# A change to a kernel

A Trainium2 kernel in Tile. Each change is traced through the code before it is run; then its result is given, and at the end why.

## The inputs

From the reference program:

~~~python
D_MODEL = 1024
BATCH = 1
SEQ = 256
DEPTH = 1
GRID_W = 64
CTX_LEN = 256
RET_HEADS = 8
RET_QK_DIM = 128
RET_V_DIM = 256
RET_QK = RET_HEADS * RET_QK_DIM
RET_V = RET_HEADS * RET_V_DIM
RET_CHUNK = 128
ROPE_BASE = 10000.0
CONV_DIM = D_MODEL
CONV_WIDTH = 31
N_BRANCHES = 2
N_GROUPS = 4
EXPERTS_PER_GROUP = 8
N_EXPERTS = N_GROUPS * EXPERTS_PER_GROUP
EXPERT_TOP_K = 2
EXPERT_FF = 512
LN_EPS = 1e-5
ALPHA = (2.0 * DEPTH) ** 0.25
BETA = (8.0 * DEPTH) ** -0.25
Q_OFF = 0
K_OFF = Q_OFF + RET_QK
V_OFF = K_OFF + RET_QK
G_OFF = V_OFF + RET_V
GLU_OFF = G_OFF + RET_V
GATE_OFF = GLU_OFF + 2 * CONV_DIM
IN_COLS = GATE_OFF + N_BRANCHES * D_MODEL
kernel_name = 'hybrid_retention_conformer_hmoe_block'
~~~

The reference program's inputs, by name, type and shape:

~~~text
x: float32 [1, 256, 1024]
c: float32 [1, 1024]
ctx: float32 [1, 256, 1024]
c_ctx: float32 [1024]
w_ada: float32 [1, 1024, 6144]
b_ada: float32 [1, 6144]
w_in: float32 [1, 1024, 10240]
b_in: float32 [1, 10240]
ret_decay_fwd: float32 [1, 8]
ret_decay_bwd: float32 [1, 8]
w_ret_out: float32 [1, 2048, 1024]
conv_dw: float32 [1, 31, 1024]
conv_dw_b: float32 [1, 1024]
conv_ln_g: float32 [1, 1024]
conv_ln_b: float32 [1, 1024]
w_conv_out: float32 [1, 1024, 1024]
b_conv_out: float32 [1, 1024]
w_mix_out: float32 [1, 1024, 1024]
b_mix_out: float32 [1, 1024]
ln1_g: float32 [1, 1024]
ln1_b: float32 [1, 1024]
w_router_grp: float32 [1, 1024, 4]
b_router_grp: float32 [1, 4]
w_router_exp: float32 [1, 1024, 32]
b_router_exp: float32 [1, 32]
w_exp_gate: float32 [1, 32, 1024, 512]
w_exp_up: float32 [1, 32, 1024, 512]
w_exp_down: float32 [1, 32, 512, 1024]
ln2_g: float32 [1, 1024]
ln2_b: float32 [1, 1024]
~~~

## The kernel

This version passes the check below. Parts that the changes do not touch are left out, as marked.

~~~python
import numpy as np
from contextlib import ExitStack
import concourse.bass as bass
import concourse.tile as tile
from concourse import mybir
from concourse._compat import with_exitstack
F32 = mybir.dt.float32
BF16 = mybir.dt.bfloat16
F32R = mybir.dt.float32r
I32 = mybir.dt.int32
AF = mybir.ActivationFunctionType
ALU = mybir.AluOpType
AX = mybir.AxisListType
PSUM = bass.MemoryType.PSUM
D = 1024
NT = 256
P = 128
K_OFF, V_OFF, G_OFF, GLU_OFF, GATE_OFF = 1024, 2048, 4096, 6144, 8192
TAPS = 31
PAD = 15
NE = 32
CAP = 64
ALPHA = 2.0 ** 0.25
# ... lines 24 to 39 stand in the diff
@with_exitstack
def tile_block(ctx, tc, a, out):
    nc = tc.nc
    V, S, G, T = nc.vector, nc.scalar, nc.gpsimd, nc.tensor
    sb = ctx.enter_context(tc.tile_pool(name="sb", bufs=1))
    dr = ctx.enter_context(tc.tile_pool(name="dr", bufs=1, space=bass.MemoryType.DRAM))
# ... lines 46 to 53 stand in the diff
        return sb.tile(list(shape), F32, tag="T1", name=name, bufs=BUFS["T1"])
    def small(shape, name, dt=F32):
        return sb.tile([P] + list(shape), dt, name=name)
    def acc(name, shape=(P, 512)):
        return pp.tile(list(shape), F32, tag="acc", name=name, bufs=5)
    def misc(name, shape=(P, 512)):
        return pp.tile(list(shape), F32, tag="misc", name=name, bufs=3)
    def load(dst, src):
        nc.sync.dma_start(dst, src)
    def gload(dst, src):
        nc.gpsimd.dma_start(dst, src)
    def bcast(dst, src, n):
# ... lines 66 to 78 stand in the diff
        T.matmul(ps, st[0], mv[1], start=False, stop=False)
        T.matmul(ps, st[1], mv[0], start=False, stop=stop)
    def keep_clock(n):
        ps = misc(f"clk{len(clk)}")
        clk.append(ps)
        for _ in range(n):
            T.matmul(ps[:, 0:P], ident, onef, start=True, stop=True)
    clk = []
    def proj_t(ps, wq, act, nk=8):
        for k in range(nk):
            mm3(ps, (wq[0][:, k, :], wq[1][:, k, :]), (act[0][:, k, :], act[1][:, k, :]),
                k == 0, k == nk - 1)
    def rstd_ops(dst, var, ve, t, scale=1.0):
        ops = [lambda: V.tensor_scalar(ve, var, scale, EPS, op0=ALU.mult, op1=ALU.add),
               lambda: V.tensor_scalar(dst.bitcast(I32), ve.bitcast(I32), -0.5, float(0x5F3759DF),
                                       op0=ALU.mult, op1=ALU.add)]
        for _ in range(3):
            ops += [lambda: V.scalar_tensor_tensor(t, dst, -0.5, dst, op0=ALU.mult, op1=ALU.mult),
# ... lines 97 to 111 left out
        V.tensor_scalar(ve, var, EPS, None, op0=ALU.add)
# ... lines 113 to 117 left out
        V.scalar_tensor_tensor(dst, t, 1.5, dst, op0=ALU.add, op1=ALU.mult)
# ... lines 119 to 121 left out
    class Slice:
        def __init__(self, src, name):
            self.src, self.name, self.q = src, name, None
        def emit(self):
            if self.q is not None:
                return
            src = self.src()
            _, n1, n2 = src.shape
            q = big("Q8", [P, 2, n1, n2], self.name, F32R)
            S.activation(q[:, 0], src, AF.Copy)
            V.tensor_sub(q[:, 1], src, q[:, 0].bitcast(F32))
            self.q = (q[:, 0], q[:, 1])
    def lazy(fn, *args):
        box = []
        def get():
            if not box:
                box.append(fn(*args))
            return box[0]
        return get
    def step(mm, post=None, w=None, taps=0, wall=False):
        steps.append((mm, post, w, taps, wall))
    def pop_conv(n):
        for _ in range(min(n, len(conv_ops))):
# ... lines 145 to 152 left out
        for i, (mm, post, w, n, wall) in enumerate(steps):
# ... lines 154 to 171 left out
    ident = sb.tile([P, P], F32, name="ident")
    G.iota(ident, pattern=[[1, P]], base=0, channel_multiplier=-1, allow_small_or_imprecise_dtypes=True)
    tri = sb.tile([P, P], BF16, name="tri")
    V.tensor_scalar(tri, ident, 0.0, None, op0=ALU.is_gt)
    V.tensor_scalar(ident, ident, 0.0, None, op0=ALU.is_equal)
    V.scalar_tensor_tensor(tri, ident, float(BIG), tri, op0=ALU.mult, op1=ALU.add)
    oneh = sb.tile([P, P], BF16, name="oneh")
    G.memset(oneh, 1.0)
    oner = sb.tile([P, P], F32R, name="oner")
    V.tensor_scalar(oner, ident, 0.0, 1.0, op0=ALU.mult, op1=ALU.add)
    onef = oner.bitcast(F32)
    zero = sb.tile([1, P], F32R, name="zero")
    V.tensor_scalar(zero, onef[0:1], 0.0, None, op0=ALU.mult)
    slot = sb.tile([P, CAP], F32, name="slot")
    G.iota(slot, pattern=[[1, CAP]], base=BIG, channel_multiplier=0, allow_small_or_imprecise_dtypes=True)
    before = sb.tile([P, 8, 8], F32, name="before")
    G.iota(before, pattern=[[-1, 8], [1, 8]], base=0, channel_multiplier=0, allow_small_or_imprecise_dtypes=True)
    V.tensor_scalar(before, before, 0.0, None, op0=ALU.is_gt)
    enum = sb.tile([P, NE], F32, name="enum")
    G.iota(enum, pattern=[[1, NE]], base=0, channel_multiplier=0, allow_small_or_imprecise_dtypes=True)
    zp = sb.tile([P, 8, NT + 2 * PAD], F32, tag="zp", name="zp", bufs=1)
    G.memset(zp[:, :, 0:PAD], 0.0)
    G.memset(zp[:, :, PAD + NT:], 0.0)
    zc = zp[:, :, 0:NT]
# ... lines 196 to 203 stand in the diff
        V.tensor_scalar(l2, l1, 1.0, None, op0=ALU.add)
        V.tensor_scalar(l3, l2, -1.0, None, op0=ALU.add)
        V.tensor_sub(l1, l1, l3)
        V.reciprocal(l3, l2)
        V.tensor_mul(l1, l1, l3)
        S.activation(l2, l2, AF.Ln)
        V.tensor_add(l1, l1, l2)
        V.scalar_tensor_tensor(lg, lgx, 0.0, l1, op0=ALU.min, op1=ALU.subtract)
    pcol = sb.tile([P, 64], F32, name="pcol")
# ... lines 213 to 242 stand in the diff
            u = row1(f"{name}{k}")
            S.activation(dst[0][:, k, :], src[:, k, :], AF.Identity, scale=sc, bias=sh)
            if r:
                S.activation(u, src[:, k, :], AF.Identity, scale=sc, bias=sh)
# ... lines 247 to 323 stand in the diff
        ac = {}
        def first(ct):
            ac[ct] = slab[:, 4 + ct % 2]
            V.tensor_scalar(ac[ct], zp[:, ct, 1:1 + NT], taps[:, ct, 1:2], pcol[:, 32 + ct:33 + ct],
                            op0=ALU.mult, op1=ALU.add)
        def tap_(j, ct):
            dst = ac[ct] if j else zp[:, ct, 0:NT]
            V.scalar_tensor_tensor(dst, zp[:, ct, j:j + NT], taps[:, ct, j:j + 1], ac[ct],
                                   op0=ALU.mult, op1=ALU.add)
        pair = (c0, c0 + 1)
        conv_ops.extend(lambda ct=ct: first(ct) for ct in pair)
        for j in list(range(2, TAPS)) + [0]:
            conv_ops.extend(lambda j=j, ct=ct: tap_(j, ct) for ct in pair)
# ... lines 337 to 367 stand in the diff
                sg = row1(f"sgz{ct}")
                S.activation(sg, ps[:, 1, :], AF.Sigmoid, bias=bcol[:, 56 + ct:57 + ct])
                V.scalar_tensor_tensor(zp[:, ct, PAD:PAD + NT], ps[:, 0, :], bcol[:, 48 + ct:49 + ct], sg,
                                       op0=ALU.add, op1=ALU.mult)
# ... lines 372 to 389 stand in the diff
        for _ in range(n):
# ... lines 391 to 443 stand in the diff
                   allow_small_or_imprecise_dtypes=True)
    def distances2(_):
        V.tensor_scalar(dist[:, 0:2], dist[:, 0:2], 0.0, None, op0=ALU.max)
    qks, vs, srs, dps, rTs = {}, {}, {}, {}, {}
    def rope_out(dst, ps, bcl, name):
        t = row1(name)
        S.activation(dst, ps, AF.Identity, bias=bcol[:, bcl:bcl + 1])
        S.activation(t[0:64], ps[64:128], AF.Identity, bias=bcol[64:128, bcl:bcl + 1])
        S.activation(t[64:128], ps[0:64], AF.Identity, bias=bcol[0:64, bcl:bcl + 1])
        V.tensor_mul(dst, dst, rope[:, 0])
        V.tensor_mul(t, t, rope[:, 1])
        V.tensor_add(dst, dst, t)
# ... lines 456 to 462 stand in the diff
                qks[p] = big("X8", [P, 2, 3, NT], f"qk{p}")
            box["ps"] = acc(f"kp{h}", (P, 2, NT))
            proj_t(box["ps"][:, 0], q, ulat)
            proj_t(box["ps"][:, 1], q, uctx)
        def post():
            rope_out(qks[p][:, hh, 0], box["ps"][:, 0], 8 + h, f"rk{h}")
            S.activation(qks[p][:, hh, 1], box["ps"][:, 1], AF.Identity, bias=bcol[:, 8 + h:9 + h])
        step(mm, post, Slice(lambda: kw[p]()[:, :, hh * P:(hh + 1) * P], f"qwk{h}"), NTAP[1])
    kw, qw, qbox = {}, {}, {}
# ... lines 472 to 478 stand in the diff
            proj_t(qbox[p][:, hh], q, ulat)
        def post():
            if hh == 1:
                for i in range(2):
                    rope_out(qks[p][:, i, 2], qbox[p][:, i], 2 * p + i, f"rq{2 * p + i}")
# ... lines 484 to 490 stand in the diff
                i = 2 * (len(nbias) % 2)
                nbias.append(name)
                box["b"] = slab[:, i:i + 2].rearrange("p i n -> p (i n)")
                bcast(box["b"], a["b_in"][0, c0:c0 + 512], 512)
                box["ps"] = [acc(f"{name}p{i}") for i in range(len(acts))]
            for i, (act, t0) in enumerate(acts):
                for kk in range(2):
                    k = 2 * kq + kk
                    mm3(box["ps"][i], (act[0][:, k, t0:t0 + P], act[1][:, k, t0:t0 + P]),
                        (wq[0][:, kk, :], wq[1][:, kk, :]), k == 0, k == 7)
        def post():
            for i in range(len(acts)):
                emit(i, box["ps"][i], box["b"])
        for kq in range(4):
            step(lambda q, kq=kq: mm(kq, q), post if kq == 3 else None,
                 Slice(lambda kq=kq: ws[kq // 2]()[:, 2 * (kq % 2):2 * (kq % 2) + 2, :], f"{name}q{kq}"), ntap)
            yield
    def proj_v(p):
        def emit(i, ps, b):
            if i == 0:
                vs[p] = big("X8", [P, 4, 512], f"v{p}")
            V.tensor_add(vs[p][:, i], ps, b)
        return proj_n(V_OFF + 512 * p, [(ulat, 0), (ulat, P), (uctx, 0), (uctx, P)], emit, f"v{p}", NTAP[3])
    def proj_g(p):
        def emit(i, ps, b):
            if i == 0:
                srs[p] = big("Y8", [P, 2, 2, 512], f"sr{p}")
            V.tensor_add(srs[p][:, 0, i], ps, b)
            S.activation(srs[p][:, 0, i], srs[p][:, 0, i], AF.Silu)
# ... lines 520 to 536 left out
    def decay(pos_, p):
        return call(pos_, step, lambda _: decay_a(p)) + call(pos_ + 1, step, lambda _: decay_b(p))
    def scores(h):
        p, hh = divmod(h, 2)
        box = {}
        def mm(_):
            for s in range(2):
                ps = box[s] = misc(f"sc{h}_{s}", (P, 2, NT))
                for mt in range(2):
                    T.matmul(ps[:, mt], qks[p][:, hh, s, mt * P:(mt + 1) * P], qks[p][:, hh, 2],
                             start=True, stop=True)
        def post():
# ... lines 549 to 553 left out
    def retain(p):
        box = {}
        def mm(_):
            for hh in range(2):
                po = box[hh] = misc(f"o{2 * p + hh}", (P, 2, NT))
                for t in range(2):
                    for mt in range(4):
                        T.matmul(po[:, t], dps[2 * p + hh][:, 1, mt, t * P:(t + 1) * P],
                                 vs[p][:, mt, hh * NT:(hh + 1) * NT], start=(mt == 0), stop=(mt == 3))
            if p == 3:
                conv_var()
        def post():
# ... lines 566 to 601 left out
    def ret_t(p, c2):
        box = {}
        def mm(_):
            if c2 == 0:
                rTs[p] = big("Y8", [P, 2, 4, NT], f"rT{p}", F32R)
            ps = box["ps"] = misc(f"rt{p}_{c2}", (P, 2, NT))
            for cc in range(2):
                for t in range(2):
                    T.transpose(ps[:, cc, t * P:(t + 1) * P],
                                srs[p][:, 1, t, (2 * c2 + cc) * P:(2 * c2 + cc + 1) * P], ident)
        def post():
            rT, ps = rTs[p], box["ps"]
            S.activation(rT[:, 0, 2 * c2:2 * c2 + 2], ps, AF.Copy)
# ... lines 615 to 621 stand in the diff
            def mm(q, i=i, box=box):
                rT = rTs[p]
                ps = box["ps"] = acc(f"ya{p}_{i}", (P, 2, NT))
                for cc in range(2):
                    proj_t(ps[:, cc], (q[0][:, :, cc * P:(cc + 1) * P], q[1][:, :, cc * P:(cc + 1) * P]),
                           (rT[:, 0], rT[:, 1]), 4)
            def post(i=i, box=box):
                if p == 0:
                    V.tensor_copy(yaT[:, 2 * i:2 * i + 2], box["ps"])
                else:
                    V.tensor_add(yaT[:, 2 * i:2 * i + 2], yaT[:, 2 * i:2 * i + 2], box["ps"])
            step(mm, post, Slice(lambda ch=ch, c2=c2: ws[ch]()[:, :, 256 * c2:256 * c2 + 256], f"qro{p}_{i}"), NTAP[5])
# ... lines 634 to 636 left out
    V.tensor_reduce(sel, ident.rearrange("p (a b) -> p b a", b=32)[:, 0:1], op=ALU.add, axis=AX.X)
    V.tensor_add(sel, sel, ident[:, 33:34])
    def ada_rest(cb):
        box = {}
# ... lines 641 to 647 stand in the diff
                for j in range(4):
                    k = 4 * r + j
                    T.matmul(ps[32 * j:32 * j + 32, :], pcol[:, k:k + 32], box[r][:, j, :],
                             start=(r == 0), stop=(r == 1))
            row = box["row"] = b2("adr")
            S.activation(row, ps, AF.Copy)
            gload(row[33:34], a["b_ada"][:, 512 * cb:512 * cb + 512])
        def total():
            ps = misc(f"adb{cb}")
            T.matmul(ps[0:1], sel, box["row"], start=True, stop=True)
            box["sum"] = b2("ads", 1)
            S.activation(box["sum"], ps[0:1], AF.Copy)
        def store():
            gload(arow[cb - 4:cb - 3], box["sum"])
# ... lines 662 to 681 left out
        T.matmul(mu, onef, csum, start=True, stop=True)
# ... lines 683 to 692 left out
    def conv_rstd():
# ... lines 694 to 701 left out
        return rstd_ops(crs, nbox["var"], ve, t, 1.0 / D)[0:2] + [newton]
    def conv_norm(E, k0):
        return lambda _: E.tensor_mul(zc[:, k0:k0 + 4], zc[:, k0:k0 + 4],
                                      nbox["rs"][:, None, :].to_broadcast([P, 4, NT]))
    def conv_act(ct):
        def go(_):
            if ct == 0:
                nbox["z"] = (big("U8", [P, 8, NT], "zh", F32R), big("U8", [P, 8, NT], "zl", F32R))
            zT = nbox["z"]
            z = row1(f"zs{ct}")
            S.activation(z, zc[:, ct], AF.Silu, scale=pcol[:, 40 + ct:41 + ct], bias=pcol[:, 48 + ct:49 + ct])
            S.activation(zT[0][:, ct], z, AF.Copy)
            V.tensor_sub(zT[1][:, ct], z, zT[0][:, ct].bitcast(F32))
        return go
    gw_, sg_ = {}, {}
    ybox = {}
# ... lines 718 to 724 stand in the diff
            box["ps"] = acc(f"gt{i}_{ct}")
            proj_t(box["ps"][:, 0:NT], q, ulat)
        def post():
            if ct % 4 == 0 and i == 0:
                if ct:
                    y_split(ct - 1)
                sg_[ct // 4] = big("X8", [P, 2, 4, NT], f"sg{ct}")
            S.activation(sg_[ct // 4][:, i, ct % 4], box["ps"][:, 0:NT], AF.Sigmoid,
                         bias=bcol[:, 64 + 8 * i + ct:65 + 8 * i + ct])
        step(mm, post, Slice(lambda: gw_[i, hb]()[:, :, cs], f"qg{i}_{ct}"))
# ... lines 735 to 741 stand in the diff
            box["ps"] = acc(f"yb{ct}")
            proj_t(box["ps"][:, 0:NT], q, nbox["z"])
        def post():
            if ct == 0:
                ybox["y"] = (big("X8", [P, 8, NT], "yh", F32R), big("X8", [P, 8, NT], "yl", F32R))
            sa, y = sg_[ct // 4][:, 0, ct % 4], sg_[ct // 4][:, 1, ct % 4]
            V.scalar_tensor_tensor(y, box["ps"][:, 0:NT], pcol[:, 56 + ct:57 + ct], y, op0=ALU.add, op1=ALU.mult)
# ... lines 749 to 751 left out
        step(mm, post, Slice(lambda: gw_["c", hb]()[:, :, cs], f"qco{ct}"))
    def y_split(ct):
        y = sg_[ct // 4][:, 1, ct % 4]
        S.activation(ybox["y"][0][:, ct], y, AF.Copy)
# ... lines 756 to 821 left out
    first = ["S8", "X8"] + ["Y8"] * 4 + ["zp", "U8"] + body + ["Y8"]
    cyc = ["S8", "X8"] + ["Y8"] * 3 + body[1:] + ["Y8"]
    slots = first + ["S8", "X8"] + ["Y8"] * 4 + ["U8"] + body[1:] + ["Y8"]
    while len(slots) < NCYC:
        slots += ["S8", "X8"] + ["Y8"] * 4 + body[1:] + ["Y8"]
    while len(slots) < 6 * NE - 24:
        slots += cyc
    while len(slots) < 6 * NE:
        slots += ["S8", "X8"] + body + ["Y8"]
    wts = {}
    plan = []
    for e0 in range(0, NE, 2):
        for e in (e0, e0 + 1):
            for nm in ("gate", "up"):
                plan += [(e, nm, r) for r in range(2)]
        if e0 == 0:
            plan = [(0, "gate", 1), (0, "up", 1), (1, "gate", 1), (1, "up", 1),
# ... lines 839 to 848 stand in the diff
            e, nm, r = plan[i]
            t = sb.tile([P, 4, 512], F32, tag=slots[i], name=f"w{nm}{e}_{r}", bufs=BUFS.get(slots[i], 1))
            if nm != "down":
                load(t, a[f"w_exp_{nm}"][0, e, 512 * r:512 * r + 512].rearrange("(p k) f -> p k f", p=P))
            elif e < NE - 2:
# ... lines 854 to 865 stand in the diff
    step(distances2)
    weave([one(proj_k, 1), one(proj_q, 0), one(proj_q, 1), proj_v(0), proj_g(0)], decay(4, 0))
    for p in range(3):
        h = 2 * p
        weave([one(proj_k, h + 2), one(proj_k, h + 3), one(proj_q, h + 2), one(proj_q, h + 3),
               proj_v(p + 1), proj_g(p + 1), ret_out(p)],
              call(1, scores, h), call(2, scores, h + 1), call(4, retain_all, p),
              call(6, ret_t, p, 0), call(7, ret_t, p, 1), decay(5, p + 1))
# ... lines 874 to 876 left out
    weave([one(gate, 0, 0), one(gate, 0, 1), one(gate, 1, 0), one(gate, 1, 1),
           one(gate, 0, 2), one(gate, 0, 3), one(gate, 1, 2), one(gate, 1, 3), ret_out(3)],
          call(1, scores, 6), call(2, scores, 7), call(4, lambda: last.append(retain(3))), call(QPOS, step, lambda _: last[0]()),
          call(TPOS, ret_t, 3, 0), call(TPOS + 1, ret_t, 3, 1), call(7, step, lambda _: load_to(2)), call(NL[0], step, lambda _: load_to(NL[1])), *norm, *act)
    step(gated_a(0))
    for ct in range(4):
# ... lines 883 to 887 left out
    for hb in (2, 3):
# ... lines 889 to 893 left out
    for ct in range(4, 8):
# ... lines 895 to 900 left out
    mixw = {}
    def mix_q(cb, kq, box):
        def mm(q):
            yT = ybox["y"]
            if kq == 0:
                box["ps"] = [acc(f"mx{cb}_{t}") for t in range(2)]
            box[kq] = q
            order = [(kq, 0), (kq, 1)]
            if cb == 1 and kq >= 2:
                order = [(2, 0)] if kq == 2 else [(3, 0), (2, 1), (3, 1)]
            for n, t in order:
                for kk in range(2):
                    k = 2 * n + kk
                    mm3(box["ps"][t], (yT[0][:, k, t * P:(t + 1) * P], yT[1][:, k, t * P:(t + 1) * P]),
                        (box[n][0][:, kk, :], box[n][1][:, kk, :]), k == 0, k == 7)
        def post():
            if kq == 3:
                cs = slice(512 * cb, 512 * cb + 512)
                r_ = [sb.tile([P, 512], F32, tag="b2", name=f"r{cb}_{t}", bufs=2) for t in range(2)]
                for t in range(2):
                    V.tensor_mul(r_[t], box["ps"][t], tmp[:, 1, cs])
                    V.tensor_add(xr[:, t, cs], xr[:, t, cs], r_[t])
# ... lines 923 to 929 stand in the diff
    def router_load(_):
        wrg = row1("wrg", (P, 2, 16))
        gload(wrg, a["w_router_grp"][0].rearrange("(r p k) e -> p r (k e)", p=P, r=2))
        wre = row1("wre", (P, 2, 128))
        gload(wre, a["w_router_exp"][0].rearrange("(r p k) e -> p r (k e)", p=P, r=2))
        G.tensor_copy(wr[:, :, 0:4], wrg.rearrange("p r (k e) -> p (r k) e", k=4))
        G.tensor_copy(wr[:, :, 4:36], wre.rearrange("p r (k e) -> p (r k) e", k=4))
        for o, n, nm in ((0, 4, "b_router_grp"), (4, 32, "b_router_exp")):
            gload(rb[:, o:o + n], bass.AP(tensor=a[nm].tensor, offset=a[nm].offset, ap=[[0, P], [1, n]]))
    def router_fold(_):
        wf = tmp[:, 0, 0:288].rearrange("p (k e) -> p k e", k=8)
        G.tensor_mul(wf, wr, bc(fsh[:, :, None], (8, 36)))
        G.tensor_mul(wr, wr, bc(fsc[:, :, None], (8, 36)))
        V.tensor_reduce(wsum[:, 0], wf.rearrange("p k e -> p e k"), op=ALU.add, axis=AX.X)
        V.tensor_reduce(wsum[:, 1], wr.rearrange("p k e -> p e k"), op=ALU.add, axis=AX.X)
    def router_fold2(_):
        ps = misc("rbias")[:, 0:72].rearrange("p (i e) -> p i e", i=2)
        T.matmul(ps, onef, wsum, start=True, stop=True)
# ... lines 948 to 956 left out
        ps = misc(f"ut{r}{t}", (P, 4, P))
# ... lines 958 to 968 left out
    for cb in range(2):
        box = {}
        for kq in range(4):
# ... lines 972 to 989 left out
    lns = [sb.tile([P, 512], F32R, tag="b2", name=f"lns{q}", bufs=2) for q in range(2)]
    for q in range(2):
        cs = slice(256 * q, 256 * q + 256)
# ... lines 993 to 1028 left out
        V.tensor_tensor(eq, vi, vj, op=ALU.is_equal)
        V.tensor_tensor(gt, vi, vj, op=ALU.is_gt)
# ... lines 1031 to 1048 left out
    def bank(tag, name, shape=(P, 512)):
        return qx.tile(list(shape), F32, tag=tag, name=name, bufs=4 if tag == "y" else 2)
# ... lines 1051 to 1057 left out
    for cb in range(2):
# ... lines 1059 to 1074 left out
        V.tensor_reduce(gm, lgr, op=ALU.max, axis=AX.X)
        V.tensor_sub(ge, lgr, bc(gm, (2, 4)))
        S.activation(ge, ge, AF.Exp)
        V.tensor_reduce(em, ig, op=ALU.max, axis=AX.X)
        V.tensor_sub(ig, ig, bc(em, (2, 8)))
        S.activation(ig, ig, AF.Exp)
        V.tensor_reduce(gs, ge, op=ALU.add, axis=AX.X)
        V.reciprocal(gs, gs)
        V.tensor_reduce(es, ig, op=ALU.add, axis=AX.X)
# ... lines 1084 to 1086 left out
        V.tensor_reduce(sw, ig, op=ALU.add, axis=AX.X)
# ... lines 1088 to 1107 left out
        for k2 in (2, 3, 0, 1):
# ... lines 1109 to 1133 left out
        ps = bank("gu", f"gu{e}", (P, 2, NT))
# ... lines 1135 to 1139 left out
        ps = [bank("gu", f"gu{e}", (P, 2, NT)) for e in range(2)]
# ... lines 1141 to 1161 left out
        for cb in range(2):
            cs = slice(512 * cb, 512 * cb + 512)
            for t in range(2):
                r_ = sb.tile([P, 512], F32, tag="b2", name=f"yr{cb}_{t}", bufs=2)
                V.tensor_mul(r_, ysum[t, cb], gtf[:, cs])
                V.tensor_add(yacc[:, t, cs], yacc[:, t, cs], r_)
    def expert_pair(e0, side):
# ... lines 1169 to 1182 left out
        pt = bank("mi", f"ht{e0}", (P, 2, 2, P))
        hT = []
        for x in range(2):
# ... lines 1186 to 1191 left out
            V.tensor_copy(hT[x], pt[:, x])
        pt = bank("mi", f"st{e0}")
        oh = [ohq[:, c % 2, t, i:i + 2].rearrange("p e s -> p (e s)").bitcast(F32) for t in range(2)]
        for t in range(2):
            T.transpose(pt[:, t * P:(t + 1) * P], oh[t], ident)
        for t in range(2):
            T.matmul(pt[:, NT:NT + 2], oh[t], W[:, t, e0:e0 + 2], start=(t == 0), stop=(t == 1))
        sT = sb.tile([P, NT], F32R, tag="T1", name=f"sT{e0}", bufs=BUFS["T1"])
        ws = sb.tile([P, 1], F32, tag="ws", name=f"ws{e0}", bufs=1)
        for x in range(2):
            V.tensor_copy(ws[64 * x:64 * x + 64], pt[64 * x:64 * x + 64, NT + x:NT + x + 1])
        V.tensor_copy(sT, pt[:, 0:NT])
        if last:
            keep_clock2(KT[0], "gu")
        next(side, None)
        ds_ = {}
        def product(ps, cb, cs):
# ... lines 1209 to 1215 stand in the diff
                             w, start=(ch == 0), stop=(ch == 3))
                    if last and (cb, ch, x) == (0, 0, 0):
                        keep_clock2(KT[1], "gu")
        def weigh(dst, ps, cs):
            V.scalar_tensor_tensor(dst, ps, ws, gtf[:, cs], op0=ALU.mult, op1=ALU.mult)
        if not last:
            places[e0] = sT, [None, None]
            for cb in range(2):
                ps = bank("mi", f"dn{e0}_{cb}")
                product(ps, cb, slice(0, 512))
                dh, dl = dhs[cb], sb.tile([P, 512], F32R, tag="b2", name=f"dl{e0}_{cb}", bufs=2)
                S.activation(dh, ps, AF.Copy, scale=ws)
                V.scalar_tensor_tensor(dl, ps, ws, dh.bitcast(F32), op0=ALU.mult, op1=ALU.subtract)
                places[e0][1][cb] = dh, dl
# ... lines 1230 to 1232 left out
        ps = [bank("gu", f"dn{e0}_1_{q}")[:, 0:256] for q in range(2)]
        ds_[1] = sb.tile([P, 512], F32, tag="b2", name=f"ds{e0}_1", bufs=2)
# ... lines 1235 to 1244 left out
        ds_[0] = sb.tile([P, 512], F32, tag="b2", name=f"ds{e0}_0", bufs=2)
# ... lines 1246 to 1256 left out
        py = {}
# ... lines 1258 to 1266 left out
    def overflow():
# ... lines 1268 to 1279 left out
        for k in range(8):
            for s in range(2):
                pt = bank("mi", f"oxt{k}_{s}", (P, 2, P))
# ... lines 1283 to 1289 left out
        with tc.For_i(0, NE, 1) as e:
# ... lines 1291 to 1308 left out
            for j in range(2):
                pt = bank("mi", f"oht{j}", (P, 2, NT))
# ... lines 1311 to 1330 left out
    for cb in range(2):
        cs = slice(512 * cb, 512 * cb + 512)
# ... lines 1333 to 1341 left out
        for _ in g0:
# ... lines 1343 to 1351 left out
    for e0 in range(0, NE, 2):
# ... lines 1353 to 1357 left out
        for _ in side:
# ... lines 1359 to 1379 left out
    for cb in (1, 0):
        cs = slice(512 * cb, 512 * cb + 512)
        S.activation(yacc[:, 1, cs], yacc[:, 1, cs], AF.Identity, scale=rs2[:, 1:2], bias=nb2[:, 1:2])
    for E, t, cb in ((V, 0, 0), (V, 0, 1), (G, 1, 1), (V, 1, 0)):
        cs = slice(512 * cb, 512 * cb + 512)
# ... lines 1385 to 1388 left out
        else:
            E.scalar_tensor_tensor(o, o, mv2[:, 0, 0:1], ln2[:, 0, cs], op0=ALU.subtract, op1=ALU.mult)
            E.scalar_tensor_tensor(o, o, rs2[:, 0:1], ln2[:, 1, cs], op0=ALU.mult, op1=ALU.add)
        nc.sync.dma_start(out[0, P * t:P * t + P, cs], o)
def constants():
    n_freq = 32
    inv = (10000.0 ** (-np.arange(n_freq) / n_freq)).astype(np.float32)
    t = np.arange(NT)
    ang = np.concatenate([(t // 64).astype(np.float32)[:, None] * inv,
                          (t % 64).astype(np.float32)[:, None] * inv], axis=-1)
# ... lines 1399 to 1415 stand in the diff
        args[name] = nc.dram_tensor(f"in_{name}_dram", arr.shape, mybir.dt.from_np(arr.dtype),
                                    kind="ExternalInput").ap()
    shape, dtype = _OUTS[0]
    out = nc.dram_tensor("out_0_dram", shape, mybir.dt.from_np(np.dtype(dtype)), kind="ExternalOutput").ap()
# ... lines 1420 to 1423 left out
~~~

## The check

Each version is built for the chip and then run in the instruction-level simulator with its race detector on. The run must end, and the outputs must be finite and agree with the reference within bounds. A version can fail by a data race, a semaphore race, a deadlock, NaN or inf, wrong values, a read of memory that it has not written, or a refusal by the build. The simulator fills memory that was never written with NaN and refuses most reads of bytes that still belong to an earlier tile. Tile gives a tile its slot at its first write; tiles of one tag take their slots in the order in which the code first writes them, while other ready work may be reordered; a deadlock over slots is found when the kernel is built. The race detector takes semaphore waits and drains, with what follows from them, as order. Queue order serves between TensorE's matmuls and transposes, except in the row-tile case below; on another engine it does not order a compute instruction's write after an earlier compute instruction's read, whatever the distance. It also counts as data races, when nothing orders them, two engines on one PSUM bank and 32-partition quadrant, reads included; two matmuls from different row tiles of one tiling mode into one bank and quadrant; and two Pool instructions in which different Q7 cores both read or both write the same 16 partitions, the cores being counted from each operand's start partition. A wait on an engine's compute instruction covers its earlier compute instructions. Most reads of SBUF or PSUM bytes last written under another tensor's name are refused, padding included.

## Change 1, to the kernel above

~~~diff
--- before.py
+++ after.py
@@ -24,16 +24,15 @@
 EPS = 1e-5
 KSCALE = 128.0 ** -0.5
 LEAD = 2
-SIDE0, SIDE = 4, 9
+SIDE0, SIDE = 2, 9
 NPOS, APOS, TPOS, QPOS, AHEAD = 7, 9, 7, 5, ()
-NTAP = (3, 5, 3, 4, 4, 2)
-KS0, KS1 = 6, 0
+NTAP = (4, 5, 3, 4, 4, 2)
+KS = 8, 4, 4
 BIG = 512
 NL = 9, 5, 0, 6, 6, 5, 7, 8, 19, 6
 NCYC = 100
 KT = 4, 4
-CTX = 2, 6, 7, 8, 2
-EB = (0, 0), (1, 0), 9
+CTX = 0, 0, 5, 6, 2
 LN2 = 16, 20
 KC0, KC1, KC2, KC3, KC4 = 0, 2, 4, 5, 6
 BUFS = {"W8": 4, "Q8": 3, "X8": 4, "Y8": 6, "U8": 4, "T1": 5, "b2": 2}
@@ -46,8 +45,6 @@
     psx = ExitStack()
     pp = psx.enter_context(tc.tile_pool(name="pp", bufs=1, space=PSUM))
     ctx.enter_context(tc.manual_schedule())
-    w_in = a["w_in"][0]
-    w_ada = a["w_ada"][0]
     def big(tag, shape, name, dt=F32):
         return sb.tile(shape, dt, tag=tag, name=name, bufs=BUFS[tag])
     def row1(name, shape=(P, NT)):
@@ -66,13 +63,13 @@
         nc.sync.dma_start(dst, bass.AP(tensor=src.tensor, offset=src.offset, ap=[[0, P], [1, n]]))
     def bc(ap, shape):
         return ap.to_broadcast([P] + list(shape))
-    def load_cols(w, c0, name):
+    def load_cols(w, i, name):
         t = big("W8", [P, 8, 256], name)
-        load(t, w[:, c0:c0 + 256].rearrange("(k p) c -> p k c", p=P))
+        load(t, w[i].rearrange("p (k c) -> p k c", k=8))
         return t
-    def load_rows(w, r0, c0, name, tag="W8"):
+    def load_rows(w, r, i, name, tag="W8"):
         t = big(tag, [P, 4, 512], name)
-        load(t, w[r0:r0 + 512, c0:c0 + 512].rearrange("(k p) c -> p k c", p=P))
+        load(t, w[r, i].rearrange("p (k c) -> p k c", k=4))
         return t
     def mm3(ps, st, mv, start, stop):
         T.matmul(ps, st[0], mv[0], start=start, stop=False)
@@ -196,8 +193,6 @@
     lgx = small((16,), "lgx")
     lg = small((16,), "lg")
     l1, l2, l3 = small((16,), "l1"), small((16,), "l2"), small((16,), "l3")
-    for i, nm in enumerate(("ret_decay_fwd", "ret_decay_bwd")):
-        gload(lgx[:, 8 * i:8 * i + 8], bass.AP(tensor=a[nm].tensor, offset=a[nm].offset, ap=[[0, P], [1, 8]]))
     def decay_rates():
         V.scalar_tensor_tensor(l1, lgx, -1.0, lgx, op0=ALU.mult, op1=ALU.max)
         S.activation(l1, l1, AF.Exp, scale=-1.0)
@@ -213,30 +208,13 @@
     mod = sb.tile([P, 2, 16], F32, name="mod")
     s32 = row1("s32", (P, 8, 32))
     V.memset(s32, 0.0)
-    def load_cond():
-        rows = row1("crow2", (16, P))
-        load(rows[0:8], a["c"].rearrange("o (r c) -> (o r) c", c=P))
-        load(rows[8:16], a["c_ctx"].rearrange("(r c) -> r c", c=P))
-        S.activation(rows, rows, AF.Silu)
-        ps = misc("pps")
-        T.transpose(ps[:, 0:16], rows, ident[:16, :16])
-        V.tensor_copy(pcol[:, 0:16], ps[:, 0:16])
-        V.tensor_copy(s32[:, :, 0], pcol[:, 0:8])
-        V.tensor_copy(s32[:, :, 1], pcol[:, 8:16])
-    def load_params():
-        rows = row1("prow", (48, P))
-        load(rows[0:16], a["b_ada"][0, 0:2048].rearrange("(r c) -> r c", c=P))
-        for i, nm in enumerate(("conv_dw_b", "conv_ln_g", "conv_ln_b", "b_conv_out")):
-            load(rows[16 + 8 * i:24 + 8 * i], a[nm][0].rearrange("(r c) -> r c", c=P))
-        return rows
-    def transpose_in(src, dst, name):
-        for k2 in range(4):
-            ps = misc(f"{name}{k2}", (P, 2, NT))
-            for kk in range(2):
-                for t in range(2):
-                    T.transpose(ps[:, kk, t * P:(t + 1) * P],
-                                src[:, t, (2 * k2 + kk) * P:(2 * k2 + kk + 1) * P], ident)
-            S.activation(dst[:, 2 * k2:2 * k2 + 2, :], ps, AF.Copy)
+    load(pcol, a["col_params"][:, 0:64])
+    S.activation(l1[:, 0:1], onef[:, 0:1], AF.Silu)
+    def cond():
+        S.activation(pcol[:, 0:16], pcol[:, 0:16], AF.Silu)
+        for r in range(2):
+            V.tensor_copy(s32[:, :, r], pcol[:, 8 * r:8 * r + 8])
+        V.tensor_scalar(pcol[:, 24:32], pcol[:, 24:32], 1.0, None, op0=ALU.add)
     def modulate(src, dst, r, k0, k1, name):
         for k in range(k0, k1):
             sh, sc = mod[:, r, k:k + 1], mod[:, r, 8 + k:9 + k]
@@ -247,77 +225,32 @@
             else:
                 V.tensor_scalar(u, src[:, k, :], sc, sh, op0=ALU.mult, op1=ALU.add)
             (G if r and k < 4 else V).tensor_sub(dst[1][:, k, :], u, dst[0][:, k, :].bitcast(F32))
-    def load_tok(name):
-        t = big("Y8", [P, 2, D], f"{name}_t")
-        load(t, a[name][0].rearrange("(t p) d -> p t d", p=P))
-        return t
     bcol = sb.tile([P, 80], F32, name="bcol")
     taps = sb.tile([P, 8, TAPS], F32, tag="wr", name="taps", bufs=1)
     xT = big("X8", [P, 8, NT], "xT")
-    brow = row1("brow", (80, P))
-    crow = big("Y8", [TAPS, D], "crow")
     ulat = (big("U8", [P, 8, NT], "ulh", F32R), big("U8", [P, 8, NT], "ull", F32R))
     uctx = (big("U8", [P, 8, NT], "uch", F32R), big("U8", [P, 8, NT], "ucl", F32R))
     adas = {}
-    def ada_load(cb, r):
-        adas["w", cb, r] = load_rows(w_ada, 512 * r, 512 * cb, f"wa{cb}_{r}")
-    def ada_half(cb, r):
-        if r == 0:
-            adas[cb] = acc(f"ada{cb}")
-        ps, w = adas[cb], adas["w", cb, r]
-        for j in range(4):
-            T.matmul(ps[32 * j:32 * j + 32, :], s32[:, 4 * r + j, :], w[:, j, :],
-                     start=(r == 0), stop=(r == 1))
-    def ada_row(cb):
-        row = adas["r", cb] = sb.tile([P, 512], F32, tag="b2", name=f"adr{cb}", bufs=2)
-        S.activation(row, adas[cb], AF.Copy)
-    def ada_mod(cb):
-        row = adas["r", cb]
-        pt = misc(f"adt{cb}", (P, 4, P))
-        for c in range(4):
-            T.transpose(pt[:, c, :], row[:, c * P:(c + 1) * P], ident)
-        m = mod[:, :, 4 * cb:4 * cb + 4]
-        V.tensor_reduce(m.rearrange("p r c -> p c r"), pt.rearrange("p c (j r) -> p c r j", r=32)[:, :, 0:2, :],
-                        op=ALU.add, axis=AX.X)
-        for r in range(2):
-            V.scalar_tensor_tensor(m[:, r], m[:, r], 1.0 if cb >= 2 else 0.0, pcol[:, 16 + 4 * cb:20 + 4 * cb],
-                                   op0=ALU.add, op1=ALU.add)
-    start = {}
-    def load_rest():
-        start["p"], start["x"] = load_params(), load_tok("x")
-    def params():
-        ps = misc("pps2")
-        T.transpose(ps[:, 0:48], start["p"], ident[:48, :48])
-        V.tensor_copy(pcol[:, 16:64], ps[:, 0:48])
-    def load_rest2():
-        load(brow, a["b_in"][0].rearrange("(r c) -> r c", c=P))
-        load(crow, a["conv_dw"][0])
-        transpose_in(start["x"], xT, "xt")
-    def more_params(_):
-        ps = misc("pbs")
-        T.transpose(ps[:, 0:80], brow, ident[:80, :80])
-        V.tensor_copy(bcol, ps[:, 0:80])
-        ps = misc("pts", (P, 8, 32))
-        for k in range(8):
-            T.transpose(ps[:, k, 0:TAPS], crow[:, k * P:(k + 1) * P], ident[:TAPS, :TAPS])
-        V.tensor_copy(taps, ps[:, :, 0:TAPS])
-    ada_load(2, 0)
-    load_cond()
-    ada_half(2, 0)
-    ada_load(2, 1)
-    decay_rates()
-    load_rest()
-    ada_half(2, 1)
-    ada_row(2)
-    params()
-    ada_mod(2)
-    ada_load(0, 0)
-    load_rest2()
-    ada_half(0, 0)
-    ada_load(0, 1)
-    ada_half(0, 1)
-    ada_row(0)
-    ada_mod(0)
+    def load_x(t, name, k0, k1):
+        load(t[:, k0:k1], a[name][:, NT * k0:NT * k1].rearrange("p (k n) -> p k n", n=NT))
+    def ada_load(k):
+        w = adas["w", k] = big("Y8", [P, 8, 256], f"wa{k}")
+        load(w, a["w_ada_m"][k].rearrange("p (k c) -> p k c", k=8))
+    def ada_mm(k):
+        ps = acc(f"ada{k}")
+        for j in range(8):
+            b = 32 * (j % 4)
+            T.matmul(ps[b:b + 32, 0:256], s32[:, j, :], adas["w", k][:, j, :], start=(j < 4), stop=(j >= 4))
+        row = adas["r", k] = sb.tile([P, 256], F32, tag="b2", name=f"adr{k}", bufs=2)
+        S.activation(row, ps[:, 0:256], AF.Copy)
+    def ada_mod(k):
+        pt = misc(f"adt{k}", (P, 2, P))
+        for c in range(2):
+            T.transpose(pt[:, c, :], adas["r", k][:, c * P:(c + 1) * P], ident)
+        m = mod.rearrange("p r (c k) -> p k c r", c=2)[:, k]
+        V.tensor_reduce(m, pt.rearrange("p c (j r) -> p c r j", r=32)[:, :, 0:2, :], op=ALU.add, axis=AX.X)
+        V.tensor_add(m, m, bc(pcol[:, 16:32].rearrange("p (c k) -> p k c", c=2)[:, k, :, None], (2, 2)))
+        modulate(xT, ulat, 0, k, k + 1, "um")
     slab = sb.tile([P, 8, NT], F32, tag="S8", name="slab", bufs=1)
     csum = slab[:, 6]
     def conv_pair(c0):
@@ -337,31 +270,25 @@
         conv_ops.append(lambda: G.tensor_add(csum, csum if c0 else zc[:, 0], zc[:, 1 if c0 == 0 else c0]))
         if c0:
             conv_ops.append(lambda: G.tensor_add(csum, csum, zc[:, c0 + 1]))
-    def load_glu(hb, r):
-        t = big("W8", [P, 4, 512], f"wz{hb}_{r}")
-        for h in range(2):
-            c0 = GLU_OFF + D * h + 256 * hb
-            load(t[:, :, 256 * h:256 * h + 256],
-                 w_in[512 * r:512 * r + 512, c0:c0 + 256].rearrange("(k p) c -> p k c", p=P))
-        return t
+    def glu_tile(hb, r):
+        gws[hb, r] = big("W8", [P, 4, 512], f"wz{hb}_{r}")
+    def load_glu(hb, r, i0=0, i1=2):
+        load(gws[hb, r][:, 2 * i0:2 * i1],
+             a["w_glu"][hb, r][:, 1024 * i0:1024 * i1].rearrange("p (k c) -> p k c", c=512))
     gws, gsl, gmm = {}, {}, {}
     def glu(hb):
-        ws = gws[hb] = [lazy(load_glu, hb, r) for r in range(2)]
         box = {}
-        def mm(kq, q, between=None):
-            if kq == 0:
+        def mm(k, q):
+            if k == 0:
                 for i in range(2):
                     box[i] = (misc if hb == 2 else acc)(f"glu{2 * hb + i}", (P, 2, NT))
                     T.matmul(box[i], zero, ulat[0][0:1, 0:2, :], start=True, stop=False)
+            kk = k % 2
             for i in range(2):
                 for h in range(2):
-                    if between and (i, h) in between:
-                        between[(i, h)]()
                     cs = slice(256 * h + P * i, 256 * h + P * i + P)
-                    for kk in range(2):
-                        k = 2 * kq + kk
-                        mm3(box[i][:, h], (q[0][:, kk, cs], q[1][:, kk, cs]), (ulat[0][:, k, :], ulat[1][:, k, :]),
-                            False, k == 7 and h == 1)
+                    mm3(box[i][:, h], (q[0][:, kk, cs], q[1][:, kk, cs]), (ulat[0][:, k, :], ulat[1][:, k, :]),
+                        False, k == 7 and h == 1)
         def post():
             for i in range(2):
                 ct, ps = 2 * hb + i, box[i]
@@ -372,18 +299,23 @@
             conv_pair(2 * hb)
         def steps_(kqs):
             for kq in kqs:
-                step(lambda q, kq=kq: mm(kq, q), post if kq == 3 else None, sl[kq], NTAP[0])
+                def both(q, kq=kq):
+                    mm(2 * kq, q)
+                    mm(2 * kq + 1, q)
+                step(both, post if kq == 3 else None, sl[kq], NTAP[0])
                 yield
-        sl = gsl[hb] = [Slice(lambda kq=kq: ws[kq // 2]()[:, 2 * (kq % 2):2 * (kq % 2) + 2, :], f"qz{hb}_{kq}")
-                        for kq in range(4)]
-        gmm[hb] = lambda kq, between=None: mm(kq, sl[kq].q, between)
-        return steps_(range(4) if hb > 2 else (2, 3))
+        def source(kq):
+            if (hb, kq // 2) not in gws:
+                glu_tile(hb, kq // 2)
+                load_glu(hb, kq // 2)
+            return gws[hb, kq // 2][:, 2 * (kq % 2):2 * (kq % 2) + 2, :]
+        sl = gsl[hb] = [Slice(lambda kq=kq: source(kq), f"qz{hb}_{kq}") for kq in range(4)]
+        gmm[hb] = lambda k: mm(k, sl[k // 2].q)
+        return steps_({0: (3,), 1: (3,), 2: (2, 3), 3: range(4)}[hb])
     cbox = {}
     def ctx_load(_):
-        cbox["t"] = load_tok("ctx")
-    def ctx_tr(_):
         cbox["T"] = big("X8", [P, 8, NT], "cT")
-        transpose_in(cbox["t"], cbox["T"], "ct")
+        load_x(cbox["T"], "ctxT", 0, 8)
     def ctx_mod(k):
         return lambda _: modulate(cbox["T"], uctx, 1, k, k + 1, "uc")
     def take(g, n):
@@ -391,53 +323,89 @@
             next(g, None)
     gl = [glu(hb) for hb in range(4)]
     def early():
-        more_params(None)
-        keep_clock(KS0)
+        ada_load(0)
+        load_x(xT, "xT", 0, 2)
+        glu_tile(0, 0)
+        load_glu(0, 0, 0, 1)
+        gload(bcol, a["col_params"][:, 64:144])
+        gload(taps, a["col_params"][:, 144:392].rearrange("p (k j) -> p k j", k=8))
+        gload(lgx, a["col_params"][:, 392:408])
+        ada_load(1)
+        glu_tile(1, 0)
+        load_glu(1, 0, 0, 1)
+        glu_tile(2, 0)
+        load_glu(2, 0, 0, 1)
+        ada_load(2)
+        load_x(xT, "xT", 2, 4)
+        ada_load(3)
+        for hb in range(3):
+            load_glu(hb, 0, 1, 2)
+        ada_load(4)
+        load_x(xT, "xT", 4, 8)
+        ada_load(5)
+        keep_clock(KS[0])
+        cond()
+        ada_mm(0)
+        keep_clock(KS[1])
+        ada_mod(0)
         gsl[0][0].emit()
-        gws[1][0]()
-        ada_load(3, 0)
-        ada_load(3, 1)
-        modulate(xT, ulat, 0, 0, 4, "um")
+        keep_clock(KS[2])
+        ada_mm(1)
+        gmm[0](0)
+        ada_mod(1)
+        ada_load(6)
+        glu_tile(0, 1)
+        load_glu(0, 1)
+        ada_load(7)
+        gsl[1][0].emit()
+        gmm[0](1)
+        gsl[2][0].emit()
+        gmm[1](0)
+        ada_mm(2)
+        gmm[1](1)
+        ada_mod(2)
         gsl[0][1].emit()
-        gmm[0](0)
-        gsl[1][0].emit()
-        gws[2][0]()
-        gmm[0](1)
-        ada_load(1, 0)
-        ada_half(3, 0)
-        ada_half(3, 1)
+        gmm[2](0)
+        ada_mm(3)
+        gmm[2](1)
+        ada_mod(3)
         gsl[1][1].emit()
-        ada_row(3)
-        ada_load(1, 1)
-        gws[0][1]()
-        gws[1][1]()
-        gmm[1](0)
-        ada_mod(3)
-        gsl[2][0].emit()
-        gmm[1](1)
+        gmm[0](2)
+        gmm[0](3)
         gsl[2][1].emit()
-        ada_half(1, 0)
-        gmm[2](0, {EB[0]: lambda: (ada_half(1, 1), ada_row(1)), EB[1]: lambda: ada_mod(1)})
-        gmm[2](1, {EB[2]: lambda: ada_mod(1)})
-        keep_clock(KS1)
+        ada_mm(4)
+        gmm[1](2)
+        ada_mod(4)
+        ada_mm(5)
+        gmm[1](3)
+        ada_mod(5)
         gsl[0][2].emit()
-        modulate(xT, ulat, 0, 4, 6, "um")
-        modulate(xT, ulat, 0, 6, 8, "um")
+        gmm[2](2)
+        ada_mm(6)
+        gmm[2](3)
+        ada_mod(6)
+        gsl[1][2].emit()
+        gmm[0](4)
+        ada_mm(7)
+        gmm[0](5)
+        ada_mod(7)
+        gsl[0][3].emit()
+        gmm[1](4)
+        gmm[1](5)
     step(lambda _: early(), wall=True)
-    takes = [0] * 2 + [1] * 2 + [2] * 2 + [3] * 4
+    takes = [0, 1] + [2] * 2 + [3] * 4
     for i, hb in enumerate(takes):
         take(gl[hb], 1)
         if i == CTX[0]:
             step(ctx_load)
-        if i == CTX[1]:
-            step(ctx_tr)
         for k in range(8):
-            if i == min(CTX[2 + k // 4] + k * CTX[4] // 4, 9):
+            if i == min(CTX[2 + k // 4] + k * CTX[4] // 4, 7):
                 step(ctx_mod(k))
     dist = big("Y8", [P, 4, 2, NT], "dist")
     rope = sb.tile([P, 2, NT], F32, tag="rope", name="rope", bufs=1)
     yaT = big("Y8", [P, 8, NT], "yaT")
     def distances(_):
+        decay_rates()
         gload(rope, a["rope_tab"])
         for i, (bs, sm, sn) in enumerate(((0, -1, 1), (0, 1, -1), (NT, -1, 1), (NT, 1, -1))):
             G.iota(dist[:, i], pattern=[[P * sm, 2], [sn, NT]], base=bs, channel_multiplier=sm,
@@ -456,7 +424,7 @@
     def proj_k(h):
         p, hh = divmod(h, 2)
         if hh == 0:
-            kw[p] = lazy(load_cols, w_in, K_OFF + 256 * p, f"wk{p}")
+            kw[p] = lazy(load_cols, a["w_qk"], 4 + p, f"wk{p}")
         box = {}
         def mm(q):
             if hh == 0:
@@ -472,7 +440,7 @@
     def proj_q(h):
         p, hh = divmod(h, 2)
         if hh == 0:
-            qw[p] = lazy(load_cols, w_in, 256 * p, f"wq{p}")
+            qw[p] = lazy(load_cols, a["w_qk"], p, f"wq{p}")
         def mm(q):
             if hh == 0:
                 qbox[p] = acc(f"qp{p}", (P, 2, NT))
@@ -484,7 +452,7 @@
         step(mm, post, Slice(lambda: qw[p]()[:, :, hh * P:(hh + 1) * P], f"qwq{h}"), NTAP[2])
     nbias = []
     def proj_n(c0, acts, emit, name, ntap):
-        ws = [lazy(load_rows, w_in, 512 * r, c0, f"{name}w{r}") for r in range(2)]
+        ws = [lazy(load_rows, a["w_vg"], r, (c0 - V_OFF) // 512, f"{name}w{r}") for r in range(2)]
         box = {}
         def mm(kq, wq):
             if kq == 0:
@@ -615,7 +583,7 @@
             V.tensor_sub(rT[:, 1, 2 * c2:2 * c2 + 2], ps, rT[:, 0, 2 * c2:2 * c2 + 2].bitcast(F32))
         step(mm, post)
     def ret_out(p):
-        ws = [lazy(load_rows, a["w_ret_out"][0], 512 * p, 512 * ch, f"wro{p}_{ch}") for ch in range(2)]
+        ws = [lazy(load_rows, a["w_ret_out"], p, ch, f"wro{p}_{ch}") for ch in range(2)]
         for i in range(4):
             ch, c2 = divmod(i, 2)
             box = {}
@@ -641,7 +609,7 @@
         def b2(name, n=P):
             return sb.tile([n, 512], F32, tag="b2", name=f"{name}{cb}", bufs=2)
         def load_r(r):
-            box[r] = load_rows(w_ada, 512 * r, 512 * cb, f"wa{cb}_{r}", "X8")
+            box[r] = load_rows(a["w_ada_r"], r, cb - 4, f"wa{cb}_{r}", "X8")
         def products():
             ps = misc(f"adp{cb}")
             for r in range(2):
@@ -718,7 +686,7 @@
     def gate(i, ct):
         hb = ct // 2
         if (i, hb) not in gw_:
-            gw_[i, hb] = lazy(load_cols, w_in, GATE_OFF + D * i + 256 * hb, f"wg{i}_{hb}")
+            gw_[i, hb] = lazy(load_cols, a["w_gates"], 4 * i + hb, f"wg{i}_{hb}")
         cs = slice((ct % 2) * P, (ct % 2) * P + P)
         box = {}
         def mm(q):
@@ -735,7 +703,7 @@
     def conv_out(ct):
         hb = ct // 2
         if ("c", hb) not in gw_:
-            gw_["c", hb] = lazy(load_cols, a["w_conv_out"][0], 256 * hb, f"wco{hb}")
+            gw_["c", hb] = lazy(load_cols, a["w_conv_out"], hb, f"wco{hb}")
         cs = slice((ct % 2) * P, (ct % 2) * P + P)
         box = {}
         def mm(q):
@@ -839,10 +807,9 @@
                     (0, "gate", 0), (0, "up", 0), (1, "gate", 0), (1, "up", 0)]
         plan += [(e, "down", cb) for cb in range(2) for e in (e0, e0 + 1)]
     ends = []
-    def load_cols_of(which, c0, n):
-        for t, src, d0 in which:
-            for h in range(2):
-                load(t[:, 2 * h:2 * h + 2, c0:c0 + n], src[h][:, :, d0 + c0:d0 + c0 + n])
+    def load_piece(which, o, n):
+        for e, t in which:
+            load(t.rearrange("p k f -> p (k f)")[:, o % 2048:o % 2048 + n], a["w_down_last"][e - (NE - 2), :, o:o + n])
     def load_to(n):
         while len(wts) < min(n, len(plan)):
             i = len(wts)
@@ -854,12 +821,14 @@
                 t = t.rearrange("p (j c) f -> p j (c f)", j=2)
                 load(t, a["w_exp_down"][0, e, 256 * r:256 * r + 256].rearrange("(p j) d -> p j d", j=2))
             else:
-                ends.append((t, a["w_exp_down"][0, e].rearrange("(h p j) d -> h p j d", h=2, j=2), 512 * r))
+                ends.append((e, t))
                 if r == 0:
-                    load_cols_of(ends[-1:], 0, 512)
+                    load_piece(ends[-1:], 0, 2048)
                 elif i == len(plan) - 1:
-                    load_cols_of(ends[-2:], 0, 256)
-                    load_cols_of(ends[-2:], 256, 256)
+                    load_piece(ends[-2:], 2048, 1024)
+                    load_piece(ends[-2:], 3072, 1024)
+                if r:
+                    t = t.rearrange("p k f -> p (k f)").rearrange("p (q k f) -> p q k f", q=2, k=4)
             wts[e, nm, r] = t
     step(distances)
     proj_k(0)
@@ -923,7 +892,7 @@
                     V.bn_stats(st1[:, t, cb], xr[:, t, cs])
         key = (cb, kq // 2)
         if key not in mixw:
-            mixw[key] = lazy(load_rows, a["w_mix_out"][0], 512 * (kq // 2), 512 * cb, f"wm{cb}_{kq // 2}")
+            mixw[key] = lazy(load_rows, a["w_mix_out"], kq // 2, cb, f"wm{cb}_{kq // 2}")
         step(mm, post, Slice(lambda: mixw[key]()[:, 2 * (kq % 2):2 * (kq % 2) + 2, :], f"qm{cb}_{kq}"))
     wr = sb.tile([P, 8, 36], F32, tag="wr", name="wr", bufs=1)
     rb = small((36,), "rb")
@@ -1209,7 +1178,8 @@
             for ch in range(4):
                 for x in range(2):
                     if last:
-                        w = wts[e0 + x, "down", cb][:, ch, cs]
+                        w = wts[e0 + x, "down", cb]
+                        w = w[:, cs.start // 256, ch] if cb else w[:, ch, cs]
                     else:
                         w = wts[e0 + x, "down", ch // 2][:, ch % 2, 512 * cb:512 * cb + 512]
                     T.matmul(ps[64 * x:64 * x + 64], hT[x][:, ch % 2, 64 * (ch // 2):64 * (ch // 2) + 64],
@@ -1399,17 +1369,51 @@
     cos, sin = np.cos(ang.astype(np.float64)).T, np.sin(ang.astype(np.float64)).T
     tab = np.stack([np.concatenate([cos, cos]), np.concatenate([-sin, sin])], axis=1)
     return {"rope_tab": np.ascontiguousarray(tab.astype(np.float32))}
-_INS = ["x", "c", "ctx", "c_ctx", "w_ada", "b_ada", "w_in", "b_in", "ret_decay_fwd", "ret_decay_bwd",
-        "w_ret_out", "conv_dw", "conv_dw_b", "conv_ln_g", "conv_ln_b", "w_conv_out", "b_conv_out",
-        "w_mix_out", "b_mix_out", "ln1_g", "ln1_b", "w_router_grp", "b_router_grp", "w_router_exp",
+def layouts(v):
+    def col(x):
+        return x.reshape(-1, P).T
+    def blocks(w, k, c):
+        r, n = w.shape
+        return w.reshape(r // (k * P), k, P, n // c, c).transpose(0, 3, 2, 1, 4).reshape(r // (k * P), n // c, P, k * c)
+    w_in, w_ada = v["w_in"][0], v["w_ada"][0]
+    gl = w_in[:, GLU_OFF:GATE_OFF].reshape(D, 2, 4, 256).transpose(0, 2, 1, 3).reshape(D, 2048)
+    am = w_ada[:, 0:2048].reshape(D, 2, 8, P).transpose(0, 2, 1, 3).reshape(D, 2048)
+    taps = v["conv_dw"][0].reshape(TAPS, 8, P).transpose(2, 1, 0).reshape(P, 8 * TAPS)
+    decay = np.concatenate([v["ret_decay_fwd"][0], v["ret_decay_bwd"][0]])
+    dl = v["w_exp_down"][0, NE - 2:].reshape(2, 2, P, 2, 2, 2, 256)
+    dl = dl.transpose(0, 2, 4, 1, 3, 5, 6)
+    out = {
+        "col_params": np.concatenate(
+            [col(v["c"][0]), col(v["c_ctx"]), col(v["b_ada"][0, 0:2048]), col(v["conv_dw_b"][0]),
+             col(v["conv_ln_g"][0]), col(v["conv_ln_b"][0]), col(v["b_conv_out"][0]), col(v["b_in"][0]), taps,
+             np.broadcast_to(decay, (P, 16))], axis=1),
+        "xT": v["x"][0].T.reshape(8, P, NT).transpose(1, 0, 2).reshape(P, 8 * NT),
+        "ctxT": v["ctx"][0].T.reshape(8, P, NT).transpose(1, 0, 2).reshape(P, 8 * NT),
+        "w_ada_m": blocks(am, 8, 256)[0],
+        "w_ada_r": blocks(w_ada[:, 2048:], 4, 512),
+        "w_glu": blocks(gl, 4, 512).transpose(1, 0, 2, 3),
+        "w_qk": blocks(w_in[:, 0:V_OFF], 8, 256)[0],
+        "w_vg": blocks(w_in[:, V_OFF:GLU_OFF], 4, 512),
+        "w_gates": blocks(w_in[:, GATE_OFF:], 8, 256)[0],
+        "w_ret_out": blocks(v["w_ret_out"][0], 4, 512),
+        "w_conv_out": blocks(v["w_conv_out"][0], 8, 256)[0],
+        "w_mix_out": blocks(v["w_mix_out"][0], 4, 512),
+        "w_down_last": np.concatenate(
+            [dl[:, :, 0].reshape(2, P, 4, 512).reshape(2, P, 2048),
+             dl[:, :, 1].transpose(0, 1, 4, 2, 3, 5).reshape(2, P, 2048)], axis=2),
+    }
+    return {k: np.ascontiguousarray(x) for k, x in out.items()}
+_INS = ["x", "b_ada", "b_in", "b_mix_out", "ln1_g", "ln1_b", "w_router_grp", "b_router_grp", "w_router_exp",
         "b_router_exp", "w_exp_gate", "w_exp_up", "w_exp_down", "ln2_g", "ln2_b"]
 _OUTS = [((1, NT, D), "float32")]
 def kernel(**inputs):
     import concourse.bacc as bacc
     from concourse.bass_utils import run_bass_kernel_spmd
     nc = bacc.Bacc("TRN2", target_bir_lowering=False, num_devices=1)
+    inputs = {name: np.asarray(x) for name, x in inputs.items()}
     feed = {name: np.ascontiguousarray(inputs[name]) for name in _INS}
     feed.update(constants())
+    feed.update(layouts(inputs))
     arrays, args = {}, {}
     for name, arr in feed.items():
         arrays[f"in_{name}_dram"] = arr
~~~

### Trace

1. Hunks in order.
 - Constants: `NTAP[0]` 3 to 4, `KS`, `CTX`, `SIDE0`; `EB` goes.
 - `load_cols`, `load_rows`: read host-blocked arrays, same W8/X8 tiles.
 - `lgx` load and `decay_rates()` move, the load into `early`, the call into `distances`.
 - `load_cond`, `load_params`: replaced by one `pcol` load plus `cond()`; `transpose_in`: by `load_x`.
 - `ada_*`: 8 blocks of 256 columns, tags Y8, acc, b2, misc; `modulate` runs one k at a time.
 - GLU: `glu_tile`/`load_glu`, `mm(k, q)` for a single k.
 - `early()`: reordered; `takes` shorter; ctx loaded already transposed.
 - Projections, gates, conv_out, ret_out, mix: new source arrays.
 - Last down weights: `load_piece` and a (q k f) view for cb 1.
 - Host: `layouts`, a shorter `_INS`.

2. Column parameters. Widths are 8+8+16+8+8+8+8 = 64, then b_in 80 to 144, taps 8*31 = 248 to 392, decay 16 to 408. The loads take 0:64, 64:144, 144:392, 392:408. These match. `pcol[:, 24:32]` holds the second half of b_ada[0:2048], the scale biases, so the +1 in `cond` lands on the scales only. `lgx` is loaded in `early` and first read by `decay_rates` in `distances`, which is stepped later. `l1[:, 0:1]` is written from `onef` and overwritten whole later.

3. `ada_mm(k)`. Is each quadrant's accumulation group sound? j=0..3 go to partitions 0, 32, 64, 96 with start True; j=4..7 revisit them with start False. The Trainium skill's PSUM page says a first_mm clears bits in its bank for only the quadrants it writes, so j=1 does not clear quadrant 0. K is 128, hence a single row tile. The row is copied whole from `ps[:, 0:256]`, all written.

4. `ada_mod(k)`. `am` block k has columns [shift k, scale k]; transposes c=0,1 fill `pt` (P,2,128). The view `p c (j r)`, r=32, keeps rows 0:2 and gives (c, r, j), reduced to (c, r). `m` is `mod` as (c, r) at k. The bias is (2,1) broadcast to (2,2). Shapes agree, and mod[:, r, k] and mod[:, r, 8+k] are what `modulate` reads.

5. Slots. Y8 has 6: wa0..wa5 fill it, wa6 follows `ada_mm(0)` and wa7 follows `ada_mm(1)`, so both find a freed slot. W8 has 4: wz0_0, wz1_0, wz2_0, wz0_1; wz1_1 comes at `gsl[1][2].emit()`, after both slices of wz0_0 were emitted. Q8 has 3: q00, q10, q20, then q01 after gmm[0](0),(1); q11 after gmm[1](0),(1); q21 after gmm[2](0),(1); q02 after gmm[0](3); q12 after gmm[1](3); q03 after gmm[2](3). Each earlier user is issued before. No cycle.

6. PSUM. acc has 5: ada0, ada1, glu0, glu1, glu2, then glu3 over freed ada0, ada2 over freed ada1, and one rotating slot for ada3..7. misc has 3: glu4 and glu5 stay live, leaving one for adt. The `clk` tiles are earlier and free on their last matmul. That fits.

7. GLU coverage. hb 0: k 0..5 in `early`, step kq 3 gives 6,7. hb 1: 0..5, then kq 3. hb 2: 0..3, then kq 2,3. hb 3: all four. `takes` = 0,1,2,2,3,3,3,3 consumes exactly those. Each slice is emitted before its `gmm`.

8. When does each `ulat` block exist? It is written only by `modulate(xT, ulat, 0, k, k + 1, "um")` at the end of `ada_mod(k)`. gmm[0](0) runs `mm(0, q)`, whose mm3 reads `ulat[0][:, 0, :]`: written by `ada_mod(0)`. The k==0 branch also runs first:
 `T.matmul(box[i], zero, ulat[0][0:1, 0:2, :], start=True, stop=False)`.
 Its moving operand covers partition 0, blocks k=0 and k=1, 512 columns. Has block 1 been written? The order in `early` is `ada_mod(0)`, `gsl[0][0].emit()`, `keep_clock(KS[2])`, `ada_mm(1)`, `gmm[0](0)`, `ada_mod(1)`. Block 1 is written by `ada_mod(1)`, one line after its read.

9. Can anything cover it? `ulh` is the first U8 tile in the printed order, its only earlier write is block 0, and no memset touches it. A dependency on a later write can order only that write after this read; it cannot supply data. In the old version `modulate(xT, ulat, 0, 0, 4, "um")` came before `gmm[0](0)`, so blocks 0 and 1 were both there. The unchanged `0:2` line no longer fits the one-block-at-a-time order.

10. Does the zero stationary operand hide it? The bytes are simulator NaN, and 0 * NaN is NaN, so columns 256..511 of glu0 and glu1 (h = 1, the sigmoid half) would start at NaN and every later accumulate would keep it. Hence the read is not harmless in value either. For gmm[1](0) and gmm[2](0), `ada_mod(1)` has already run, so those reads are good; only hb 0 is hit, i = 0 and 1.

11. Remaining places. xT pieces: `load_x` 0:2, 2:4, 4:8 all come before their `modulate`. `w_down_last`: the first 2048 columns are (ch, f) for cb 0; the second 2048 are (q, ch, 256), matching `w[:, cs.start // 256, ch]` with pieces 2048+1024 and 3072+1024. `w_glu` transposed to [hb, r] has 256 value then 256 gate columns, matching `cs`. `w_vg` index (c0 - V_OFF)//512 covers V and G. `w_ada_r` is indexed `cb - 4` from column 2048. No further fault shows.

12. Weighing. The one finding does not depend on schedule: gmm[0](0) reads `ulat[0][0:1, 1, :]` before any instruction writes it. Its consequence downstream would be NaN in the conv branch, but the never-written read is met first and is the cause. The forecast is a failure as a read of unwritten memory, with NaN as the alternative way of reporting the same event.

Verdict before the run: it reads memory that it has not written, or goes out of bounds (chance of passing: 4 in 100).

### Result

The version read memory that it had not written, or went out of bounds.

~~~text
RuntimeError: Attempt to read data for sbuf tensor ulh_101 (id: 26) accessed memory that's partially uninitialized
~~~

## Trying a fix

Steps 8 to 10 found this fault: `ulh_101` is `ulat[0]`, partly uninitialized because only block 0 exists at `gmm[0](0)`. A repair can supply block 1 before that read. Swapping two calls in `early` does so and keeps the block-wise order; later `gmm` calls already follow `ada_mod(1)`.

~~~diff
--- before.py
+++ after.py
@@ -352,6 +352,6 @@
         keep_clock(KS[2])
         ada_mm(1)
+        ada_mod(1)
         gmm[0](0)
-        ada_mod(1)
         ada_load(6)
         glu_tile(0, 1)
~~~

Block 1 of `ulh` is now written before the zero matmul of hb 0 covers blocks 0 and 1, and hb 1 and hb 2 come later still. The slot order within each tag of PSUM stays as it was: `ada1` before `glu0`, and `adt1` before the glu tiles of hb 2. No tile is added. What remains is a second fault, in the host layouts or the re-ordered loads, that the early stop hid; the trace checked several of those, so passing is likely. Chance of passing: 88 in 100.

The patched version passed the check.

The run confirms that no unwritten byte of `ulat` is read once `ada_mod(1)` stands before `gmm[0](0)`; it was not run on a chip. The patch cures the fault. It gives up an overlap: the block 0 products of `gmm[0](0)` now queue behind the transposes of `ada_mod(1)`, though they need block 0 alone. The two-block operand `ulat[0][0:1, 0:2, :]` was the other place to mend.

## Why change 1 failed

A matmul's moving operand has to be written over its whole extent before it is read, even where the stationary side is zero. The rule is the check's refusal of memory that the version has not written. Before the change, `modulate(xT, ulat, 0, 0, 4, "um")` came before `gmm[0](0)` and protected the opening matmul.

On a chip (not run), the stationary `zero` cancels any finite leftover. A NaN or infinity among leftover bytes would poison the h = 1 half. What those bytes hold is not known, so harm is unclear.

The trace in hindsight. The forecast was right. Step 8 decided it, by setting the two-block operand against the one-block `ada_mod` order; step 9 named what had protected the line before. The result settles the open choice in step 12: the checker stops at the read, so NaN never gets to appear. The failing run left the closings of steps 3, 4 and 11 unproven; the patched version, which differs from it by the order of two calls, passed and showed no second fault there. The statement in step 9 that nothing else writes `ulh` rests on the printed lines, since parts of the kernel are left out; the message bears it out.

To carry over. When a whole-tensor producer is split into pieces interleaved with its consumers, recheck every consumer's full slice, including dummy operands multiplied by zero, against the pieces written by then.
